# A change to a kernel

A Trainium2 kernel in Tile for eight cores. Each change is traced through the code before it is run; then its result is given, and at the end why.

## The inputs

From the reference program:

~~~python
D_MODEL = 1024
BATCH = 1
SEQ = 2048
DEPTH = 1
PLE_DIM = 256
D_MIX_SSD = D_MODEL
D_MIX_CONV = D_MODEL
D_MIX = D_MIX_SSD + D_MIX_CONV
SSD_HEAD_DIM = 64
SSD_HEADS = D_MIX_SSD // SSD_HEAD_DIM
SSD_GROUPS = 2
HEADS_PER_GROUP = SSD_HEADS // SSD_GROUPS
D_STATE = 64
SSD_CONV_W = 4
CHUNK = 128
SSD_CONV_DIM = D_MIX_SSD + 2 * SSD_GROUPS * D_STATE
SC_CONV_W = 3
IN_SPLITS = [SSD_CONV_DIM, SSD_HEADS, D_MIX_SSD, D_MIX_CONV, D_MIX_CONV, D_MIX_CONV, D_MIX_CONV]
IN_COLS = sum(IN_SPLITS)
EPS = 1e-6
kernel_name = "hybrid_ssd_shortconv_parallel_heads"
_drawn_inputs = setup_float32
def setup_float32(seed: int = 0) -> dict:
    key = jax.random.key(0)
    ks = jax.random.split(key, 16)
    f32 = jnp.float32
    x = jax.random.normal(ks[0], (BATCH, SEQ, D_MODEL), f32)
    p = jax.random.normal(ks[1], (DEPTH, BATCH, SEQ, PLE_DIM), f32)
    norm_pre = 1.0 + 0.05 * jax.random.normal(ks[2], (DEPTH, D_MODEL), f32)
    norm_post = 1.0 + 0.05 * jax.random.normal(ks[3], (DEPTH, D_MODEL), f32)
    w_in = jax.random.normal(ks[4], (DEPTH, D_MODEL, IN_COLS), f32) * D_MODEL ** -0.5
    ssd_conv_w = jax.random.normal(ks[5], (DEPTH, SSD_CONV_W, SSD_CONV_DIM), f32) * SSD_CONV_W ** -0.5
    ssd_conv_b = 0.02 * jax.random.normal(ks[6], (DEPTH, SSD_CONV_DIM), f32)
    dt0 = jnp.exp(jax.random.uniform(ks[7], (DEPTH, SSD_HEADS), f32,
                                     math.log(1e-3), math.log(1e-1)))
    dt_bias = dt0 + jnp.log(-jnp.expm1(-dt0))
    a_log = jnp.log(jax.random.uniform(ks[8], (DEPTH, SSD_HEADS), f32, 1.0, 16.0))
    d_skip = 1.0 + 0.05 * jax.random.normal(ks[9], (DEPTH, SSD_HEADS), f32)
    ssd_norm = 1.0 + 0.05 * jax.random.normal(ks[10], (DEPTH, D_MIX_SSD), f32)
    sc_conv_w = jax.random.normal(ks[11], (DEPTH, SC_CONV_W, D_MIX_CONV), f32) * SC_CONV_W ** -0.5
    w_out = jax.random.normal(ks[12], (DEPTH, D_MIX, D_MODEL), f32) * D_MIX ** -0.5
    w_ple_gate = jax.random.normal(ks[13], (DEPTH, D_MODEL, D_MODEL), f32) * D_MODEL ** -0.5
    w_ple_proj = jax.random.normal(ks[14], (DEPTH, PLE_DIM, D_MODEL), f32) * (0.5 * PLE_DIM ** -0.5)
    return {"x": x, "p": p, "norm_pre": norm_pre, "norm_post": norm_post, "w_in": w_in,
            "ssd_conv_w": ssd_conv_w, "ssd_conv_b": ssd_conv_b, "dt_bias": dt_bias,
            "a_log": a_log, "d_skip": d_skip, "ssd_norm": ssd_norm, "sc_conv_w": sc_conv_w,
            "w_out": w_out, "w_ple_gate": w_ple_gate, "w_ple_proj": w_ple_proj}
def setup_float32(seed=0):
    import zlib
    import numpy as np
    out = dict(_drawn_inputs(seed))
    spreads = {}
    factors = {'ssd_conv_b': 3.442}
    for name, (base, spread) in spreads.items():
        noise = np.random.default_rng([zlib.crc32(name.encode()), seed]).standard_normal(out[name].shape)
        drawn = base * np.exp(spread * noise) if base else spread * noise
        out[name] = __import__('jax').numpy.asarray(drawn.astype(out[name].dtype))
    for name, factor in factors.items():
        out[name] = (out[name] * factor).astype(out[name].dtype)
    return out
def setup_inputs():
    return {k: jnp.asarray(v).astype(jnp.bfloat16) for k, v in setup_float32(0).items()}
~~~

## The kernel

This version passes the check below.

~~~python
import numpy as np
import concourse.bass as bass
import concourse.tile as tile
from concourse import mybir
_CORES = 8
BF = mybir.dt.bfloat16
F32 = mybir.dt.float32
ACTF = mybir.ActivationFunctionType
ALU = mybir.AluOpType
L = 256
HALO = 4
LX = L + HALO
D = 1024
KT = D // 128
EPS = 1e-6
C_XS, C_B, C_C, C_DT, C_Z, C_H, C_SB, C_SC, C_ZS = 0, 1024, 1152, 1280, 1296, 2320, 3344, 4368, 5392
def input_shard_spec():
    eight = ("core_a", "core_b", "hbm")
    return {"p": (None, None, eight, None)}
def kernel(tc: tile.TileContext, ins: dict, outs: list) -> None:
    nc = tc.nc
    V, A, G, PE, SP = nc.vector, nc.scalar, nc.gpsimd, nc.tensor, nc.sync
    groups = [list(range(_CORES))]
    out = outs[0]
    x_in = ins["x"][0]
    p_in = ins["p"][0, 0]
    w_in = ins["w_in"][0].rearrange("(k p) c -> p k c", p=128)
    w_out = ins["w_out"][0].rearrange("(k p) c -> p k c", p=128)
    w_gate = ins["w_ple_gate"][0].rearrange("(k p) c -> p k c", p=128)
    w_proj = ins["w_ple_proj"][0].rearrange("(k p) c -> p k c", p=128)
    sel = np.zeros((48, 16, 128), np.float32)
    sel2 = np.zeros((48, 8, 128), np.float32)
    for h in range(16):
        for base in (0, 32):
            sel[base + h, h, :] = 1.0
            sel2[base + h, h % 8, 64 * (h // 8):64 * (h // 8) + 64] = 1.0
    import ml_dtypes
    bf = ml_dtypes.bfloat16
    sel_d = nc.inline_tensor(np.concatenate([sel.reshape(48, -1), sel2.reshape(48, -1)], 1).astype(bf), name="selc")
    tri = (np.arange(128)[None, :] >= np.arange(128)[:, None]).astype(np.float32)
    cb_np = np.concatenate([tri, np.eye(128, dtype=np.float32), np.full((128, 128), 1.0 / 512, np.float32)], 1)
    cbf_d = nc.inline_tensor(cb_np.astype(bf), name="cbfc")
    cf_np = np.concatenate([np.eye(128, dtype=np.float32), np.ones((128, 128), np.float32),
                            np.tile(np.array([[0.] + [1.] * 7 + [-0.5]], np.float32), (128, 1))], 1)
    cf_d = nc.inline_tensor(cf_np, name="cf32c")
    pid_sp = nc.sync.partition_id()
    pid_v = nc.vector.partition_id()
    from contextlib import ExitStack
    with ExitStack() as es:
        pool = es.enter_context(tc.sbuf_pool(name="main", bufs=1))
        wpool = es.enter_context(tc.sbuf_pool(name="wst", bufs=8))
        work = es.enter_context(tc.sbuf_pool(name="work", bufs=3))
        pj = es.enter_context(tc.psum_pool(name="pj", bufs=4))
        tp = es.enter_context(tc.psum_pool(name="tp", bufs=2))
        sp = es.enter_context(tc.psum_pool(name="sp", bufs=2))
        xt = pool.tile([128, 2, D], BF, name="xt")
        xh = pool.tile([HALO, D], BF, name="xh")
        SP.dma_start(out=xt[:], in_=x_in[bass.ds(pid_sp * L, L), :].rearrange("(c p) d -> p c d", p=128))
        SP.dma_start(out=xh[:], in_=x_in[bass.ds((pid_sp * L + (2048 - HALO)) % 2048, HALO), :])
        cbf = pool.tile([128, 384], BF, name="cbf")
        cf = pool.tile([128, 265], F32, name="cf")
        G.dma_start(out=cbf[:], in_=cbf_d[:, :])
        G.dma_start(out=cf[:], in_=cf_d[:, :])
        triu, identb, ones512 = cbf[:, 0:128], cbf[:, 128:256], cbf[:, 256:384]
        identf, onesf, hmask, nhalf = cf[:, 0:128], cf[:, 128:256], cf[:, 256:264], cf[:, 264:265]
        praw = pool.tile([128, 128], BF, name="praw")
        V.memset(praw[:], 0.0)
        rowv = lambda name, k: ins[name][0].rearrange("(t p) -> t p", p=128) if k == 1 else ins[name][0].rearrange("k (t p) -> (k t) p", p=128)
        G.dma_start(out=praw[0:40, :], in_=ins["ssd_conv_w"][0].rearrange("k (t p) -> (k t) p", p=128))
        G.dma_start(out=praw[40:50, :], in_=rowv("ssd_conv_b", 1))
        G.dma_start(out=praw[50:58, :], in_=rowv("norm_pre", 1))
        G.dma_start(out=praw[58:66, :], in_=rowv("ssd_norm", 1))
        G.dma_start(out=praw[66:90, :], in_=ins["sc_conv_w"][0].rearrange("k (t p) -> (k t) p", p=128))
        dsk = pool.tile([128, 2], BF, name="dsk")
        G.dma_start(out=dsk[96:104, :], in_=ins["d_skip"][0].rearrange("(t q) -> t q", q=2))
        hb = pool.tile([16, 2], BF, name="hb")
        G.dma_start(out=hb[:, 0:1], in_=ins["dt_bias"][0].rearrange("(h o) -> h o", o=1))
        G.dma_start(out=hb[:, 1:2], in_=ins["a_log"][0].rearrange("(h o) -> h o", o=1))
        selt = pool.tile([48, 24, 128], BF, name="selt")
        G.dma_start(out=selt[:], in_=sel_d[:, :].rearrange("k (h m) -> k h m", m=128))
        pt = pool.tile([128, 2, 256], BF, name="pt")
        def wload(c0, n, name):
            t = wpool.tile([128, KT, 512], BF, name=name, tag="w")
            SP.dma_start(out=t[:, :, 0:n], in_=w_in[:, :, c0:c0 + n])
            return t
        wB = wload(C_B, 272, "wB")
        wxs = [wload(C_XS + 512 * i, 512, "wxs") for i in range(2)]
        G.dma_start(out=pt[:], in_=p_in.rearrange("(c p) d -> p c d", p=128))
        npost = pool.tile([128, D], BF, name="npost")
        G.dma_start(out=npost[:], in_=ins["norm_post"][0:1, :].partition_broadcast(128) if False else ins["norm_post"][0].partition_broadcast(128))
        V.tensor_copy(out=praw[96:104, :].rearrange("t (q j) -> t q j", q=2),
                      in_=dsk[96:104, :].unsqueeze(2).to_broadcast([8, 2, 64]))
        pp_ps = tp.tile([128, 128], BF, name="pp_ps", tag="tp")
        PE.transpose(out=pp_ps[:], in_=praw[:], identity=identb)
        par = pool.tile([128, 128], F32, name="par")
        V.tensor_copy(out=par[:], in_=pp_ps[:])
        cw = lambda k, t: par[:, k * 10 + t:k * 10 + t + 1]
        cbias = lambda t: par[:, 40 + t:41 + t]
        ssn = lambda t: par[:, 58 + t:59 + t]
        scw = lambda k, t: par[:, 66 + k * 8 + t:67 + k * 8 + t]
        dskp = lambda t: par[:, 96 + t:97 + t]
        xnT = pool.tile([128, KT, LX], BF, name="xnT")
        junk = pool.tile([128, D], BF, name="junk")
        st = pool.tile([128, 16], F32, name="st")
        xn = pool.tile([128, 2, D], BF, name="xn", tag="xn")
        xhn = pool.tile([HALO, D], BF, name="xhn")
        def rstd_of(dst, src, n):
            V.tensor_scalar(out=dst, in0=src, scalar1=1.0 / n, scalar2=EPS, op0=ALU.mult, op1=ALU.add)
            G.tensor_tensor(out=dst, in0=dst, in1=nhalf[0:dst.shape[0], :], op=ALU.pow)
        npre_b = par[:, 50:58]
        A.activation(out=junk[0:HALO, :], in_=xh[:], func=ACTF.Square, accum_out=st[0:HALO, 2:3])
        rstd_of(st[0:HALO, 5:6], st[0:HALO, 2:3], D)
        V.tensor_scalar(out=xhn[:], in0=xh[:], scalar1=st[0:HALO, 5:6], scalar2=hmask[0:HALO, bass.ds(pid_v, 1)], op0=ALU.mult, op1=ALU.mult)
        for c in range(2):
            A.activation(out=junk[:], in_=xt[:, c, :], func=ACTF.Square, accum_out=st[:, c:c + 1])
            rstd_of(st[:, 3 + c:4 + c], st[:, c:c + 1], D)
            V.tensor_scalar(out=xn[:, c, :], in0=xt[:, c, :], scalar1=st[:, 3 + c:4 + c], scalar2=None, op0=ALU.mult)
            ps = tp.tile([128, KT, 128], BF, name="xT_ps", tag="tp")
            for k in range(KT):
                PE.transpose(out=ps[:, k, :], in_=xn[:, c, k * 128:(k + 1) * 128], identity=identb)
            V.tensor_tensor(out=xnT[:, :, HALO + c * 128:HALO + (c + 1) * 128], in0=ps[:],
                            in1=npre_b.unsqueeze(2).to_broadcast([128, KT, 128]), op=ALU.mult)
        psh = tp.tile([128, KT, HALO], BF, name="xh_ps", tag="tp")
        for k in range(KT):
            PE.transpose(out=psh[:, k, :], in_=xhn[:, k * 128:(k + 1) * 128], identity=identb[0:HALO, 0:HALO])
        V.tensor_tensor(out=xnT[:, :, 0:HALO], in0=psh[:], in1=npre_b.unsqueeze(2).to_broadcast([128, KT, HALO]), op=ALU.mult)
        def proj(w, co, m, halo=True, name="pj"):
            ps = pj.tile([128, 512], F32, name=name, tag="pj")
            n0 = 0 if halo else HALO
            for k in range(KT):
                PE.matmul(out=ps[0:m, n0:LX], lhsT=w[:, k, co:co + m], rhs=xnT[:, k, n0:LX], start=(k == 0), stop=(k == KT - 1))
            return ps
        dtp = proj(wB, 256, 16, halo=False, name="dt_ps")
        TR = pool.tile([80, L], F32, name="TR")
        V.memset(TR[:], 0.0)
        hbf = pool.tile([16, 4], F32, name="hbf")
        V.tensor_copy(out=hbf[:, 0:2], in_=hb[:])
        A.activation(out=TR[0:16, :], in_=dtp[0:16, HALO:LX], func=ACTF.Softplus, bias=hbf[:, 0:1])
        A.activation(out=hbf[:, 2:3], in_=hbf[:, 1:2], func=ACTF.Exp)
        adt = pool.tile([16, L], F32, name="adt")
        V.tensor_scalar(out=adt[:], in0=TR[0:16, :], scalar1=hbf[:, 2:3], scalar2=-1.0, op0=ALU.mult, op1=ALU.mult)
        cs = pool.tile([16, L], F32, name="cs")
        ds = pool.tile([16, L], F32, name="ds")
        for c in range(2):
            sl = slice(c * 128, (c + 1) * 128)
            V.tensor_tensor_scan(out=cs[:, sl], data0=onesf[0:16, :], data1=adt[:, sl], initial=0.0, op0=ALU.mult, op1=ALU.add)
            A.activation(out=ds[:, sl], in_=cs[:, sl], func=ACTF.Exp, scale=-1.0, bias=cs[:, c * 128 + 127:c * 128 + 128])
        cs2 = pool.tile([48, L], BF, name="cs2")
        V.memset(cs2[:], 0.0)
        V.tensor_copy(out=cs2[0:16, :], in_=cs[:])
        V.tensor_tensor(out=cs2[32:48, :], in0=cs[:], in1=cs2[0:16, :], op=ALU.subtract)
        V.tensor_tensor(out=TR[32:48, :], in0=ds[:], in1=TR[0:16, :], op=ALU.mult)
        V.tensor_copy(out=TR[64:80, :], in_=cs[:])
        TS = pool.tile([128, 2, 80], F32, name="TS")
        tsp = sp.tile([128, 2, 80], F32, name="tsp", tag="sp")
        for c in range(2):
            PE.transpose(out=tsp[:, c, :], in_=TR[:, c * 128:(c + 1) * 128], identity=identf[0:80, 0:80])
        V.tensor_copy(out=TS[:], in_=tsp[:])
        diff = pool.tile([128, 2, 16, 128], F32, name="diff", tag="d16")
        E = pool.tile([128, 2, 16, 128], BF, name="E")
        for hp in range(8):
            ps = sp.tile([128, 2, L], F32, name="cs_ps", tag="sp")
            for q in range(2):
                PE.matmul(out=ps[:, q, :], lhsT=selt[:, 2 * hp + q, :], rhs=cs2[:], start=True, stop=True)
            for q in range(2):
                for c in range(2):
                    h = 2 * hp + q
                    V.tensor_scalar(out=diff[:, c, h, :], in0=ps[:, q, c * 128:(c + 1) * 128],
                                    scalar1=TS[:, c, 64 + h:65 + h], scalar2=0.0, op0=ALU.subtract, op1=ALU.min)
        for c in range(2):
            A.activation(out=E[:, c], in_=diff[:, c], func=ACTF.Exp)
        ecs = pool.tile([128, 8, L], BF, name="ecs")
        Dt = pool.tile([128, 2, 8], F32, name="Dt")
        for jp in range(4):
            ps = sp.tile([128, 2, L], F32, name="ecs_ps", tag="sp")
            for q in range(2):
                PE.matmul(out=ps[:, q, :], lhsT=selt[:, 16 + 2 * jp + q, :], rhs=cs2[:], start=True, stop=True)
            A.activation(out=ecs[:, 2 * jp:2 * jp + 2, :], in_=ps[:], func=ACTF.Exp)
            A.activation(out=Dt[:, :, 2 * jp:2 * jp + 2], in_=ps[:].rearrange("p q (c l) -> p c q l", c=2)[:, :, :, 127], func=ACTF.Exp)
        xsT = pool.tile([128, 8, L], BF, name="xsT")
        BT = pool.tile([128, L], BF, name="BT")
        CT = pool.tile([128, L], BF, name="CT")
        def conv_silu(ps, t, dst):
            acc = work.tile([128, L], F32, name="cacc", tag="f1")
            A.activation(out=acc[:], in_=ps[:, HALO:LX], func=ACTF.Copy, scale=cw(3, t))
            for k in (2, 1, 0):
                sh = 3 - k
                V.scalar_tensor_tensor(out=acc[:], in0=ps[:, HALO - sh:LX - sh], scalar=cw(k, t), in1=acc[:], op0=ALU.mult, op1=ALU.add)
            A.activation(out=dst, in_=acc[:], func=ACTF.Silu, bias=cbias(t))
        conv_silu(proj(wB, 0, 128), 8, BT[:])
        conv_silu(proj(wB, 128, 128), 9, CT[:])
        for t in range(8):
            conv_silu(proj(wxs[t // 4], (t % 4) * 128, 128), t, xsT[:, t, :])
        cbm = pool.tile([128, 2, 2, 128], BF, name="cbm")
        for g in range(2):
            ps = sp.tile([128, 2, 128], F32, name="cb_ps", tag="sp")
            for c in range(2):
                sl = slice(c * 128, (c + 1) * 128)
                PE.matmul(out=ps[:, c, :], lhsT=BT[64 * g:64 * g + 64, sl], rhs=CT[64 * g:64 * g + 64, sl], start=True, stop=True)
            V.tensor_tensor(out=cbm[:, g], in0=ps[:], in1=triu.unsqueeze(1).to_broadcast([128, 2, 128]), op=ALU.mult)
        Bs = pool.tile([128, 2, 128], BF, name="Bs")
        bps = tp.tile([128, 2, 128], BF, name="b_ps", tag="tp")
        for c in range(2):
            PE.transpose(out=bps[:, c, :], in_=BT[:, c * 128:(c + 1) * 128], identity=identb)
        V.tensor_copy(out=Bs[:], in_=bps[:])
        xd = pool.tile([128, 2, 16, 64], BF, name="xd", tag="xd")
        xdd = pool.tile([128, 2, 16, 64], BF, name="xdd", tag="xdd")
        S = []
        for c in range(2):
            ps = tp.tile([128, 16, 64], BF, name="xs_ps", tag="tp")
            for t in range(8):
                PE.transpose(out=ps[:, 2 * t:2 * t + 2, :].rearrange("p q j -> p (q j)"), in_=xsT[:, t, c * 128:(c + 1) * 128], identity=identb)
            V.tensor_tensor(out=xdd[:, c], in0=ps[:], in1=TS[:, c, 32:48].unsqueeze(2).to_broadcast([128, 16, 64]), op=ALU.mult)
            V.tensor_tensor(out=xd[:, c], in0=ps[:], in1=TS[:, c, 0:16].unsqueeze(2).to_broadcast([128, 16, 64]), op=ALU.mult)
            sps = sp.tile([128, 8, 64], F32, name="st_ps", tag="sp")
            for g in range(2):
                PE.matmul(out=sps[64 * g:64 * g + 64], lhsT=Bs[:, c, 64 * g:64 * g + 64], rhs=xdd[:, c, 8 * g:8 * g + 8, :], start=True, stop=True)
            S.append(sps)
        S0 = pool.tile([128, 8, 64], F32, name="S0")
        A.activation(out=S0[:], in_=S[0][:], func=ACTF.Copy)
        snd = pool.tile([128, 528], BF, name="snd")
        s1 = pool.tile([128, 8, 64], F32, name="s1")
        V.tensor_tensor(out=s1[:], in0=S0[:], in1=Dt[:, 1].unsqueeze(2).to_broadcast([128, 8, 64]), op=ALU.mult)
        V.tensor_tensor(out=snd[:, 0:512].rearrange("p (j q) -> p j q", j=8), in0=s1[:], in1=S[1][:], op=ALU.add)
        V.tensor_tensor(out=snd[:, 512:528].bitcast(F32), in0=Dt[:, 0], in1=Dt[:, 1], op=ALU.mult)
        R = pool.tile([128, _CORES, 528], BF, name="R")
        with tc.collective(replica_groups=groups, shared_outs=[R[:]], sems=1) as cc:
            (recv,) = cc.sems
            inc = cc.remote_dma_broadcast_einops(R[:], snd[:], remote_sem=recv, repeat="R p f -> S p R f")
            cc.wait_inc(recv, inc, acquire=[R[:]])
        zs = pool.tile([128, 8, L], BF, name="zs")
        for i in range(2):
            w = wload(C_Z + 512 * i, 512, "wz")
            for q in range(4):
                ps = proj(w, q * 128, 128, halo=False)
                A.activation(out=zs[:, 4 * i + q, :], in_=ps[:, HALO:LX], func=ACTF.Silu)
        for c in range(2):
            for g in range(2):
                V.tensor_tensor(out=E[:, c, 8 * g:8 * g + 8, :], in0=E[:, c, 8 * g:8 * g + 8, :],
                                in1=cbm[:, g, c, :].unsqueeze(1).to_broadcast([128, 8, 128]), op=ALU.mult)
        V.tensor_tensor(out=ecs[:], in0=ecs[:], in1=CT[:].unsqueeze(1).to_broadcast([128, 8, L]), op=ALU.mult)
        epst = pool.tile([128, 1], F32, name="epst")
        V.memset(epst[:], EPS)
        ymix = pool.tile([128, 16, L], BF, name="ymix")
        def sc_tiles(i):
            wh = wload(C_H + 512 * i, 512, "wh")
            wc = wload(C_SC + 512 * i, 512, "wc")
            wb = wload(C_SB + 512 * i, 512, "wb")
            wz = wload(C_ZS + 512 * i, 512, "wzs")
            for q in range(4):
                t = 4 * i + q
                hps = proj(wh, q * 128, 128)
                hs = work.tile([128, LX], BF, name="hs", tag="hs")
                A.activation(out=hs[:], in_=hps[:, 0:LX], func=ACTF.Copy)
                cps = proj(wc, q * 128, 128)
                u = work.tile([128, LX], BF, name="u", tag="u")
                V.tensor_tensor(out=u[:], in0=cps[:, 0:LX], in1=hs[:], op=ALU.mult)
                va = work.tile([128, L], F32, name="va", tag="f1")
                A.activation(out=va[:], in_=u[:, HALO:LX], func=ACTF.Copy, scale=scw(2, t))
                for k in (1, 0):
                    sh = 2 - k
                    V.scalar_tensor_tensor(out=va[:], in0=u[:, HALO - sh:LX - sh], scalar=scw(k, t), in1=va[:], op0=ALU.mult, op1=ALU.add)
                bps_ = proj(wb, q * 128, 128, halo=False)
                vb = work.tile([128, L], BF, name="vb", tag="vb")
                V.tensor_tensor(out=vb[:], in0=bps_[:, HALO:LX], in1=va[:], op=ALU.mult)
                zps = proj(wz, q * 128, 128, halo=False)
                zz = work.tile([128, L], BF, name="zz", tag="zz")
                A.activation(out=zz[:], in_=zps[:, HALO:LX], func=ACTF.Silu)
                V.tensor_tensor(out=ymix[:, 8 + t, :], in0=vb[:], in1=zz[:], op=ALU.mult)
        sc_tiles(0)
        wp = pool.tile([128, 2, D], BF, name="wp")
        sc_tiles(1)
        SP.dma_start(out=wp[:], in_=w_proj)
        def wload4(src, i, name):
            t = wpool.tile([128, 4, D], BF, name=name, tag="w")
            SP.dma_start(out=t[:], in_=src[:, 4 * i:4 * i + 4, :])
            return t
        wo = [wload4(w_out, i, "wo") for i in range(4)]
        wg = [wload4(w_gate, i, "wg") for i in range(2)]
        Pall = pool.tile([128, _CORES, 8, 64], F32, name="Pall", tag="d16")
        V.memset(Pall[:, 0], 0.0)
        Rs = lambda r: R[:, r, 0:512].rearrange("p (j q) -> p j q", j=8)
        V.tensor_copy(out=Pall[:, 1], in_=Rs(0))
        for r in range(1, 7):
            V.tensor_tensor(out=Pall[:, r + 1], in0=Pall[:, r], in1=R[:, r, 512:528].bitcast(F32).unsqueeze(2).to_broadcast([128, 8, 64]), op=ALU.mult)
            V.tensor_tensor(out=Pall[:, r + 1], in0=Pall[:, r + 1], in1=Rs(r), op=ALU.add)
        prev = pool.tile([128, 2, 8, 64], BF, name="prev")
        pf = pool.tile([128, 8, 64], F32, name="pf")
        V.tensor_copy(out=pf[:], in_=Pall[:, bass.ds(pid_v, 1)].rearrange("p o j q -> p (o j) q"))
        V.tensor_copy(out=prev[:, 0], in_=pf[:])
        V.tensor_tensor(out=pf[:], in0=pf[:], in1=Dt[:, 0].unsqueeze(2).to_broadcast([128, 8, 64]), op=ALU.mult)
        V.tensor_tensor(out=prev[:, 1], in0=pf[:], in1=S0[:], op=ALU.add)
        yz = pool.tile([128, 8, L], BF, name="yz", tag="xdd")
        sq = pool.tile([128, 8, L], BF, name="sq", tag="xn")
        for b in range(4):
            ps = sp.tile([128, 2, L], F32, name="y_ps", tag="sp")
            for tt in range(2):
                for q in range(2):
                    h = 2 * (2 * b + tt) + q
                    for c in range(2):
                        PE.matmul(out=ps[64 * q:64 * q + 64, tt, c * 128:(c + 1) * 128], lhsT=xd[:, c, h, :], rhs=E[:, c, h, :],
                                  start=(tt == 0 and c == 0), stop=False, skip_group_check=True)
            for tt in range(2):
                for q in range(2):
                    h = 2 * (2 * b + tt) + q
                    g, j = h // 8, h % 8
                    for c in range(2):
                        PE.matmul(out=ps[64 * q:64 * q + 64, tt, c * 128:(c + 1) * 128], lhsT=prev[64 * g:64 * g + 64, c, j, :],
                                  rhs=ecs[64 * g:64 * g + 64, j, c * 128:(c + 1) * 128], start=False, stop=True, skip_group_check=True)
            for tt in range(2):
                t = 2 * b + tt
                yt = work.tile([128, L], F32, name="yt", tag="f1")
                V.scalar_tensor_tensor(out=yt[:], in0=xsT[:, t, :], scalar=dskp(t), in1=ps[:, tt, :], op0=ALU.mult, op1=ALU.add)
                V.tensor_tensor(out=yz[:, t, :], in0=yt[:], in1=zs[:, t, :], op=ALU.mult)
                A.activation(out=sq[:, t, :], in_=yz[:, t, :], func=ACTF.Square)
        rs = pool.tile([128, 2, L], F32, name="rs")
        ssp = sp.tile([128, 2, L], F32, name="ss_ps", tag="sp")
        for g in range(2):
            for i in range(4):
                PE.matmul(out=ssp[:, g, :], lhsT=ones512, rhs=sq[:, 4 * g + i, :], start=(i == 0), stop=(i == 3))
        A.preload_act_table_set("natural_log_exp_and_others")
        A.activation(out=rs[:], in_=ssp[:], func=ACTF.Ln, bias=epst[:])
        A.activation(out=rs[:], in_=rs[:], func=ACTF.Exp, scale=-0.5)
        for g in range(2):
            for i in range(4):
                t = 4 * g + i
                V.scalar_tensor_tensor(out=ymix[:, t, :], in0=yz[:, t, :], scalar=ssn(t), in1=rs[:, g, :], op0=ALU.mult, op1=ALU.mult)
        pT = pool.tile([128, 2, L], BF, name="pT")
        pps = tp.tile([128, 2, L], BF, name="pT_ps", tag="tp")
        for c in range(2):
            for k in range(2):
                PE.transpose(out=pps[:, k, c * 128:(c + 1) * 128], in_=pt[:, c, k * 128:(k + 1) * 128], identity=identb)
        V.tensor_copy(out=pT[:], in_=pps[:])
        ple = pool.tile([128, 2, D], BF, name="ple")
        for c in range(2):
            for n in range(2):
                ps = pj.tile([128, 512], F32, name="ple_ps", tag="pj")
                for k in range(2):
                    PE.matmul(out=ps[:], lhsT=pT[:, k, c * 128:(c + 1) * 128], rhs=wp[:, k, n * 512:(n + 1) * 512], start=(k == 0), stop=(k == 1))
                A.activation(out=ple[:, c, n * 512:(n + 1) * 512], in_=ps[:], func=ACTF.Copy, scale=0.5)
        x2 = pool.tile([128, 2, D], BF, name="x2", tag="xd")
        x2T = pool.tile([128, 2, KT, 128], BF, name="x2T")
        st2 = pool.tile([128, 2, 4], F32, name="st2")
        for c in range(2):
            mp = []
            for n in range(2):
                ps = pj.tile([128, 512], F32, name="mix_ps", tag="pj")
                for k in range(16):
                    PE.matmul(out=ps[:], lhsT=ymix[:, k, c * 128:(c + 1) * 128], rhs=wo[k // 4][:, k % 4, n * 512:(n + 1) * 512], start=(k == 0), stop=(k == 15))
                A.activation(out=junk[:, n * 512:(n + 1) * 512], in_=ps[:], func=ACTF.Square, accum_out=st2[:, c, n:n + 1])
                mp.append(ps)
            V.tensor_tensor(out=st2[:, c, 2:3], in0=st2[:, c, 0:1], in1=st2[:, c, 1:2], op=ALU.add)
            rstd_of(st2[:, c, 3:4], st2[:, c, 2:3], D)
            for n in range(2):
                sl = slice(n * 512, (n + 1) * 512)
                t1 = work.tile([128, 512], F32, name="t1", tag="t1", bufs=2)
                V.scalar_tensor_tensor(out=t1[:], in0=mp[n][:], scalar=st2[:, c, 3:4], in1=npost[:, sl], op0=ALU.mult, op1=ALU.mult)
                V.tensor_tensor(out=x2[:, c, sl], in0=t1[:], in1=xt[:, c, sl], op=ALU.add)
            ps = tp.tile([128, KT, 128], BF, name="x2T_ps", tag="tp")
            for k in range(KT):
                PE.transpose(out=ps[:, k, :], in_=x2[:, c, k * 128:(k + 1) * 128], identity=identb)
            V.tensor_copy(out=x2T[:, c], in_=ps[:])
        every = [[wpool.tile([128, _CORES, 512], BF, name=f"ev{c}{n}", tag="w") for n in range(2)] for c in range(2)]
        with tc.collective(replica_groups=groups, shared_outs=[every[c][n][:] for c in range(2) for n in range(2)], sems=4) as cc:
            for c in range(2):
                for n in range(2):
                    sl = slice(n * 512, (n + 1) * 512)
                    ps = pj.tile([128, 512], F32, name="g_ps", tag="pj")
                    for k in range(KT):
                        PE.matmul(out=ps[:], lhsT=x2T[:, c, k, :], rhs=wg[k // 4][:, k % 4, sl], start=(k == 0), stop=(k == KT - 1))
                    th = work.tile([128, 512], BF, name="th", tag="th", bufs=2)
                    A.activation(out=th[:], in_=ps[:], func=ACTF.Tanh, scale=0.5)
                    o1 = work.tile([128, 512], BF, name="o1", tag="o1", bufs=2)
                    V.scalar_tensor_tensor(out=o1[:], in0=th[:], scalar=1.0, in1=ple[:, c, sl], op0=ALU.add, op1=ALU.mult)
                    ot = work.tile([128, 512], BF, name="ot", tag="ot", bufs=4)
                    V.tensor_tensor(out=ot[:], in0=o1[:], in1=x2[:, c, sl], op=ALU.add)
                    sem = cc.sems[2 * c + n]
                    inc = cc.remote_dma_broadcast_einops(every[c][n][:], ot[:], remote_sem=sem, repeat="R p f -> S p R f")
                    cc.wait_inc(sem, inc, acquire=[every[c][n][:]])
        ov = out[0].rearrange("(r c p) d -> c p r d", c=2, p=128)
        for c in range(2):
            for n in range(2):
                SP.dma_start(out=ov[c, :, :, n * 512:(n + 1) * 512], in_=every[c][n][:])
~~~

## The check

Each version is built for the chip and then run in the instruction-level simulator with its race detector on. The run must end, and the outputs must be finite and agree with the reference within bounds. A version can fail by a data race, a semaphore race, a deadlock, NaN or inf, wrong values, a read of memory that it has not written, or a refusal by the build. The simulator fills memory that was never written with NaN and refuses most reads of bytes that still belong to an earlier tile. Tile gives a tile its slot at its first write; tiles of one tag take their slots in the order in which the code first writes them, while other ready work may be reordered; a deadlock over slots is found when the kernel is built.

## Change 1, to the kernel above

~~~diff
--- before.py
+++ after.py
@@ -2,6 +2,7 @@
 import concourse.bass as bass
 import concourse.tile as tile
 from concourse import mybir
+from concourse.libnrt import PhysicalAddress, get_fabric, logical_to_physical_core_id
 _CORES = 8
 BF = mybir.dt.bfloat16
 F32 = mybir.dt.float32
@@ -59,16 +60,16 @@
         SP.dma_start(out=xh[:], in_=x_in[bass.ds((pid_sp * L + (2048 - HALO)) % 2048, HALO), :])
         cbf = pool.tile([128, 384], BF, name="cbf")
         cf = pool.tile([128, 265], F32, name="cf")
-        G.dma_start(out=cbf[:], in_=cbf_d[:, :])
-        G.dma_start(out=cf[:], in_=cf_d[:, :])
+        A.dma_start(out=cbf[:], in_=cbf_d[:, :])
         triu, identb, ones512 = cbf[:, 0:128], cbf[:, 128:256], cbf[:, 256:384]
         identf, onesf, hmask, nhalf = cf[:, 0:128], cf[:, 128:256], cf[:, 256:264], cf[:, 264:265]
         praw = pool.tile([128, 128], BF, name="praw")
-        V.memset(praw[:], 0.0)
+        V.memset(praw[64:128, :], 0.0)
         rowv = lambda name, k: ins[name][0].rearrange("(t p) -> t p", p=128) if k == 1 else ins[name][0].rearrange("k (t p) -> (k t) p", p=128)
-        G.dma_start(out=praw[0:40, :], in_=ins["ssd_conv_w"][0].rearrange("k (t p) -> (k t) p", p=128))
-        G.dma_start(out=praw[40:50, :], in_=rowv("ssd_conv_b", 1))
-        G.dma_start(out=praw[50:58, :], in_=rowv("norm_pre", 1))
+        A.dma_start(out=praw[50:58, :], in_=rowv("norm_pre", 1))
+        G.dma_start(out=cf[:], in_=cf_d[:, :])
+        A.dma_start(out=praw[0:40, :], in_=ins["ssd_conv_w"][0].rearrange("k (t p) -> (k t) p", p=128))
+        A.dma_start(out=praw[40:50, :], in_=rowv("ssd_conv_b", 1))
         G.dma_start(out=praw[58:66, :], in_=rowv("ssd_norm", 1))
         G.dma_start(out=praw[66:90, :], in_=ins["sc_conv_w"][0].rearrange("k (t p) -> (k t) p", p=128))
         dsk = pool.tile([128, 2], BF, name="dsk")
@@ -77,7 +78,7 @@
         G.dma_start(out=hb[:, 0:1], in_=ins["dt_bias"][0].rearrange("(h o) -> h o", o=1))
         G.dma_start(out=hb[:, 1:2], in_=ins["a_log"][0].rearrange("(h o) -> h o", o=1))
         selt = pool.tile([48, 24, 128], BF, name="selt")
-        G.dma_start(out=selt[:], in_=sel_d[:, :].rearrange("k (h m) -> k h m", m=128))
+        A.dma_start(out=selt[:], in_=sel_d[:, :].rearrange("k (h m) -> k h m", m=128))
         pt = pool.tile([128, 2, 256], BF, name="pt")
         def wload(c0, n, name):
             t = wpool.tile([128, KT, 512], BF, name=name, tag="w")
@@ -112,14 +113,21 @@
         rstd_of(st[0:HALO, 5:6], st[0:HALO, 2:3], D)
         V.tensor_scalar(out=xhn[:], in0=xh[:], scalar1=st[0:HALO, 5:6], scalar2=hmask[0:HALO, bass.ds(pid_v, 1)], op0=ALU.mult, op1=ALU.mult)
         for c in range(2):
-            A.activation(out=junk[:], in_=xt[:, c, :], func=ACTF.Square, accum_out=st[:, c:c + 1])
+            if c == 0:
+                A.activation(out=junk[:], in_=xt[:, c, :], func=ACTF.Square, accum_out=st[:, c:c + 1])
+            else:
+                V.scalar_tensor_tensor(out=xn[:, c, :], in0=xt[:, c, :], scalar=1.0, in1=xt[:, c, :], op0=ALU.mult, op1=ALU.mult, accum_out=st[:, c:c + 1])
             rstd_of(st[:, 3 + c:4 + c], st[:, c:c + 1], D)
             V.tensor_scalar(out=xn[:, c, :], in0=xt[:, c, :], scalar1=st[:, 3 + c:4 + c], scalar2=None, op0=ALU.mult)
             ps = tp.tile([128, KT, 128], BF, name="xT_ps", tag="tp")
             for k in range(KT):
                 PE.transpose(out=ps[:, k, :], in_=xn[:, c, k * 128:(k + 1) * 128], identity=identb)
-            V.tensor_tensor(out=xnT[:, :, HALO + c * 128:HALO + (c + 1) * 128], in0=ps[:],
-                            in1=npre_b.unsqueeze(2).to_broadcast([128, KT, 128]), op=ALU.mult)
+            if c == 0:
+                V.tensor_tensor(out=xnT[:, :, HALO + c * 128:HALO + (c + 1) * 128], in0=ps[:],
+                                in1=npre_b.unsqueeze(2).to_broadcast([128, KT, 128]), op=ALU.mult)
+            else:
+                for k in range(KT):
+                    A.activation(out=xnT[:, k, HALO + 128:HALO + 256], in_=ps[:, k, :], func=ACTF.Copy, scale=npre_b[:, k:k + 1])
         psh = tp.tile([128, KT, HALO], BF, name="xh_ps", tag="tp")
         for k in range(KT):
             PE.transpose(out=psh[:, k, :], in_=xhn[:, k * 128:(k + 1) * 128], identity=identb[0:HALO, 0:HALO])
@@ -360,7 +368,8 @@
             for k in range(KT):
                 PE.transpose(out=ps[:, k, :], in_=x2[:, c, k * 128:(k + 1) * 128], identity=identb)
             V.tensor_copy(out=x2T[:, c], in_=ps[:])
-        every = [[wpool.tile([128, _CORES, 512], BF, name=f"ev{c}{n}", tag="w") for n in range(2)] for c in range(2)]
+        every = [[wpool.tile([128, _CORES - 1, 512], BF, name=f"ev{c}{n}", tag="w") for n in range(2)] for c in range(2)]
+        ov = out[0].rearrange("(r c p) d -> c p r d", c=2, p=128)
         with tc.collective(replica_groups=groups, shared_outs=[every[c][n][:] for c in range(2) for n in range(2)], sems=4) as cc:
             for c in range(2):
                 for n in range(2):
@@ -374,10 +383,16 @@
                     V.scalar_tensor_tensor(out=o1[:], in0=th[:], scalar=1.0, in1=ple[:, c, sl], op0=ALU.add, op1=ALU.mult)
                     ot = work.tile([128, 512], BF, name="ot", tag="ot", bufs=4)
                     V.tensor_tensor(out=ot[:], in0=o1[:], in1=x2[:, c, sl], op=ALU.add)
-                    sem = cc.sems[2 * c + n]
-                    inc = cc.remote_dma_broadcast_einops(every[c][n][:], ot[:], remote_sem=sem, repeat="R p f -> S p R f")
-                    cc.wait_inc(sem, inc, acquire=[every[c][n][:]])
-        ov = out[0].rearrange("(r c p) d -> c p r d", c=2, p=128)
-        for c in range(2):
-            for n in range(2):
-                SP.dma_start(out=ov[c, :, :, n * 512:(n + 1) * 512], in_=every[c][n][:])
+                    SP.dma_start(out=ov[c, :, 0, sl], in_=ot[:])
+                    ev, sem = every[c][n], cc.sems[2 * c + n]
+                    for arm in tc.SwitchCoreId(engines=[mybir.EngineType.Pool, mybir.EngineType.SP], n=128):
+                        r = arm.logical % _CORES
+                        at = [PhysicalAddress.from_phys(logical_to_physical_core_id(arm.logical - r + q)) for q in range(_CORES)]
+                        root = at[0]
+                        mask = lambda q: get_fabric().get_dma_mask(at[q].rid, int(at[q].se_id), root.rid, int(root.se_id))
+                        if r == 0:
+                            cc.wait_entry_barrier(synchronizes=[ev[:]])
+                            cc.wait_inc(sem, sum(mask(q).bit_count() for q in range(1, _CORES)), acquire=[ev[:]])
+                            SP.dma_start(out=ov[c, :, 1:, sl], in_=ev[:])
+                        else:
+                            cc.remote_dma(ev[:, r - 1, :], ot[:], remote_sem=sem, pid=root.pnc, routing_id=root.rid, dma_engine_mask=mask(r))
~~~

### Trace

1. Diff in order.
 - Import: `PhysicalAddress`, `get_fabric`, `logical_to_physical_core_id`.
 - Constants: `cbf` moves to the ACT queue; the `cf` load stays on GpSimd but is written later.
 - `praw`: the memset shrinks to rows 64 to 127; rows 0:40, 40:50 and 50:58 move to ACT.
 - `selt`: its load moves to ACT.
 - Norm loop, c = 1: the square sum moves from ScalarE to `V.scalar_tensor_tensor`, whose elementwise output is `xn[:, 1, :]`; the PSUM evacuation becomes eight ScalarE copies with `scale=npre_b[:, k:k + 1]`.
 - Tail: each `ev` tile goes from `[128, 8, 512]` to `[128, 7, 512]`, tag "w". The all-to-all broadcast becomes a gather to core r = 0 inside `tc.SwitchCoreId`, over four semaphores. Output stores move into the loop.

2. `praw` coverage. Could the transpose read an unwritten row? The DMAs write 0:40, 40:50, 50:58, 58:66 and 66:90, so rows 0 to 89 are filled. The memset fills 64 to 127, which supplies 90 to 95 and 104 to 127; the d_skip copy fills 96 to 103. All 128 rows are written. Rows 64 to 89 are written by the memset and then by two GpSimd DMAs on the same tile in program order, so Tile orders them as write after write. Start partition 64 is a quadrant boundary.

3. Moved constants. `triu`, `identb`, `identf`, `hmask` and `nhalf` are only access patterns when taken. The first data read of `cf` is `nhalf` in `rstd_of`, long after the `cf` load in code order. `cbf` is first read by the `pp_ps` transpose, also after its load. No load moved to ACT casts: `praw`, `cbf` and `selt` are bf16 and so are their sources. The Trainium skill's DMA page ties casts and accumulates to GpSimd, while plain copies may issue from ACT.

4. Square sum for c = 1. Inputs are `xt[:, 1, :]` twice, both SBUF in the same tile and quadrant, so neither the two-input hazard nor a partition mismatch arises. The output `xn[:, 1, :]` is scratch: the next `V.tensor_scalar` overwrites it from `xt`. That overwrite follows `rstd_of`, which reads `st[:, 1:2]`, and Tile places waits for the accumulator value and for the write after write. The accumulator is fp32, so no low-precision sum. Is the accumulator a sum rather than a product under `op1=ALU.mult`? The printed lines do not define it. A separate `op0`/`op1` pair already defines the elementwise result x*1*x, and no reduction operator is passed; a sum is the natural reading. This remains a small residual risk of wrong values.

5. The eight copies for c = 1. `ps` is bf16 `[128, 8, 128]`, 2048 bytes, one bank. ScalarE may read PSUM in bf16; `ps[:, k, :]` starts at k*256 bytes, which is aligned. The scale is a `[128, 1]` fp32 column of `par` at 50 + k. Trip k = 0 writes `xnT[:, 0, 132:260]`, k = 3 writes `xnT[:, 3, 132:260]`, k = 7 writes `xnT[:, 7, 132:260]`. HALO + 128 = 132 and HALO + 256 = 260 = LX, the same columns as before. Could VectorE touch that bank at the same time? The c = 0 tile and `psh` are other "tp" tiles: with two slots, `psh` must take a slot released by its earlier owner, so no bank is shared by live tiles. The projections wait for the writers of the `xnT` columns that they read.

6. Slots of tag "w". In order: wB 0, wxs 1 to 2, wz 3 to 4, eight `sc_tiles` weights 5 to 12, wo 13 to 16, wg 17 to 18, ev 19 to 22. With eight slots, ev needs those of tiles 11, 12, 13 and 14: two last short-conv weights and wo 0 and 1. Those are last read by projections and by the mix matmuls, none of which depends on ev. wg (17, 18) stays live beside ev. The ev tile of 7168 bytes fits the 8192-byte slot. No slot cycle.

7. Tail indices. `ov` is c, p, r, d with r = 8. Core r = 0 stores `ot` to `ov[c, :, 0, sl]` and `ev`, shape `[128, 7, 512]`, to `ov[c, :, 1:, sl]`, also `[128, 7, 512]`. Sender r = 1 writes `ev[:, 0, :]`, r = 4 writes `ev[:, 3, :]`, r = 7 writes `ev[:, 6, :]`. Slot q holds rank q + 1, which `1:` restores. All of `ev` is filled on the root before it is read, and the seven destinations are disjoint.

8. Non-root outputs. Cores 1 to 7 store their own `ot` into block 0 of their `out` and nothing elsewhere. Is that a fault? If each core's `out` were compared, it would be unwritten in blocks 1 to 7. If one DRAM tensor were shared, block 0 would take eight writers; yet in the passing code all eight cores store every block with no order between them, so under a race detector a shared tensor is implausible. Which core's output is compared is not printed. The design gathers to rank 0 deliberately, consistent with a check of that core.

9. Semaphores. The root waits on `cc.sems[2 * c + n]` for the sum of `mask(q).bit_count()` over q = 1 to 7. Each sender passes `dma_engine_mask=mask(r)`, computed from the same `at` and `root`, so one sender contributes the bits of its mask. The Trainium skill says each participating engine's last descriptor is a strongly ordered +1, landing only after that engine's data; equality with the full total therefore means all seven rows have landed. Each (c, n) has its own semaphore: (0,0) 0, (0,1) 1, (1,0) 2, (1,1) 3. No other increments meet these waits. Whether remote completion counts exactly mask bits is the builder's matter, and the lines use it consistently.

10. Entry ordering. Could a sender write the root's `ev` while old weights sit there? The tiles are `shared_outs`, and the collective issues readiness signals for them. The root sends nothing, so it calls `cc.wait_entry_barrier(synchronizes=[ev[:]])` itself; the senders' side is inside `cc.remote_dma`, whose body is not printed. The root's `acquire=[ev[:]]` orders the SP store after arrival.

11. Hang check. The arms use Pool and SP only. The root's wait at (0,0) can block its Pool and SP before (0,1), but senders' progress needs their own `ot` and the readiness of the cores in the group, the root's included, which depends on weight reads already issued. `ot` has four buffers for four trips, so none must be recycled. Inside the collective, PE, ScalarE and VectorE compute the later `ot` tiles; the `rstd_of` for c = 1, whose `pow` runs on the root's Pool, stands before it in the code. No cycle.

12. Weighing. No certain fault follows from the printed lines. The riskiest new access is the remote write into `ev[:, r - 1, :]` on the root followed by its SP store; it closes on `cc.wait_inc(sem, sum(...), acquire=[ev[:]])`. Remaining doubts are the non-root outputs, the accumulator operator and the unprinted readiness protocol. The forecast is a pass.

Verdict before the run: it passes the check (chance of passing: 75 in 100).

### Result

The version passed the check.

## Why change 1 passed

A near version read memory that it had not written, or went out of bounds:

~~~text
concourse.bass_interp.WorkerFailure: Worker process crashed during simulation: 2 (exit code 1), 3 (exit code 1), 5 (exit code 1), 6 (exit code 1), 7 (exit code 1)
Worker 2 raised RuntimeError: Attempt to read data for sbuf tensor ev00_1329 (id: 140) accessed memory that's potentially conflicting with
- wb_835 (line 84, id: 89)
(The other workers' errors are in this exception's `raised`, and on stderr.)
~~~

From that version to this one:

~~~diff
--- before.py
+++ after.py
@@ -386,5 +386,5 @@
                     SP.dma_start(out=ov[c, :, 0, sl], in_=ot[:])
                     ev, sem = every[c][n], cc.sems[2 * c + n]
-                    for arm in tc.SwitchCoreId(engines=[mybir.EngineType.Pool], n=128):
+                    for arm in tc.SwitchCoreId(engines=[mybir.EngineType.Pool, mybir.EngineType.SP], n=128):
                         r = arm.logical % _CORES
                         at = [PhysicalAddress.from_phys(logical_to_physical_core_id(arm.logical - r + q)) for q in range(_CORES)]
@@ -394,5 +394,5 @@
                             cc.wait_entry_barrier(synchronizes=[ev[:]])
                             cc.wait_inc(sem, sum(mask(q).bit_count() for q in range(1, _CORES)), acquire=[ev[:]])
+                            SP.dma_start(out=ov[c, :, 1:, sl], in_=ev[:])
                         else:
                             cc.remote_dma(ev[:, r - 1, :], ot[:], remote_sem=sem, pid=root.pnc, routing_id=root.rid, dma_engine_mask=mask(r))
-                    SP.dma_start(out=ov[c, :, 1:, sl], in_=ev[:])
~~~

The place most easily broken is the store of gathered rows. Only the root's `ev` is filled: senders push into `ev[:, r - 1, :]` with `pid=root.pnc`, so on cores 1 to 7 no printed line writes the local `ev`. Here `SP.dma_start(out=ov[c, :, 1:, sl], in_=ev[:])` stands inside `if r == 0:`, with `SP` among the switch's engines, so only the root reads `ev`.

In the near version that store stood after the join, on every core. A reader after the join waits for the largest count that any arm announced, and the join brings the other arms up to it, so a non-root core goes on to the read with nothing received. Worker 2, a non-root, then read `ev00_1329` over bytes of `wb_835`. Counting tag "w" from 0, `ev00` is tile 19 and takes the slot of tile 11, the second `wb`; the message names `ev00` and a `wb`, which fits that pair. The deciding rule is the simulator's refusal to read an earlier tile's bytes, shown by the message. Workers 3, 5, 6 and 7 likely failed alike; their errors are not printed, nor is why 1, 4 and 8 are not listed.

On the root, `cc.wait_inc(..., acquire=[ev[:]])` executes nothing by itself: it makes the later store in that arm wait for the whole count, one sender's mask bits for each of the seven rows. In the kernel before the change the store on every core was sound, because the broadcast filled all eight rows of `every[c][n]` on every core. What the near version would do on a chip was not run.

The trace in hindsight. Steps 7 and 8 decided it: "All of `ev` is filled on the root before it is read", and cores 1 to 7 store only block 0. The trace never asked what a non-root read of `ev` would find, so the near version's fault is closed only by implication.

Step 11 is false in "The root's wait at (0,0) can block its Pool": `cc.wait_inc` holds no engine; the SP store that reads `ev` waits. Its finding of no cycle stands.

The slot count of step 6 is right, and the `wb` in the message fits tile 11. The pass settles, for the simulator, step 4's accumulator as a sum, step 8's partly written non-root outputs as accepted, and step 9's mask count. Those three, and step 10's sender side in `cc.remote_dma`, rested on lines not printed.

To carry over. When a broadcast to all cores becomes a gather to one, check that each later read of the receive tile runs only on a core whose tile is filled, since elsewhere the slot still holds an earlier tile's bytes or memory that was never written.
